# A change to a kernel

A Trainium2 kernel in raw Bass. Each change is traced through the code before it is run; then its result is given, and at the end why.

## The inputs

From the reference program:

~~~python
D_MODEL = 1024
BATCH = 1
SEQ = 256
DEPTH = 2
EPS = 1e-5
HEAD_DIM = 64
SSD_HEADS = 8
SSD_WIDTH = SSD_HEADS * HEAD_DIM
SSD_GROUPS = 2
SSD_STATE = 128
SSD_CHUNK = 128
CONV_K = 4
XBC_WIDTH = SSD_WIDTH + 2 * SSD_GROUPS * SSD_STATE
MOBA_HEADS = 4
MOBA_WIDTH = MOBA_HEADS * HEAD_DIM
MOBA_BLOCK = 256
MOBA_TOPK = 3
MOBA_QBLOCK = 64
SWA_HEADS = 4
SWA_KV_HEADS = 2
SWA_WIDTH = SWA_HEADS * HEAD_DIM
SWA_KV_WIDTH = SWA_KV_HEADS * HEAD_DIM
SWA_WINDOW = 128
SWA_BLOCK = 128
MIX_WIDTH = SSD_WIDTH + MOBA_WIDTH + SWA_WIDTH
N_IN = SSD_WIDTH + XBC_WIDTH + SSD_HEADS + 3 * MOBA_WIDTH + SWA_WIDTH + 2 * SWA_KV_WIDTH
PEER_HEADS = 8
PEER_TOPK = 16
PEER_NKEYS = 128
PEER_EXPERTS = PEER_NKEYS * PEER_NKEYS
PEER_DKEY = 256
PEER_HALF = PEER_DKEY // 2
PEER_CHUNK = 128
NSA_HEADS = 8
NSA_HEAD_DIM = 64
NSA_KV_HEADS = 2
NSA_GROUP = NSA_HEADS // NSA_KV_HEADS
NSA_WIDTH = NSA_HEADS * NSA_HEAD_DIM
KV_WIDTH = NSA_KV_HEADS * NSA_HEAD_DIM
CMP_LEN = 32
CMP_STRIDE = 16
def setup_inputs(seed=0):
    out = dict(first_inputs(seed))
    for name, value in second_inputs(seed + 1).items():
        if name != "x":
            out[name + "_2"] = value
    return out
def setup_inputs(seed=0):
    import zlib
    import numpy as np
    out = dict(_drawn_inputs(seed))
    spreads = {}
    factors = {'norm2_g': 2.884,
     'conv_b': 4.935,
     'ssd_norm_g': 3.953,
     'moba_norm_g': 4.514,
     'swa_sinks': 3.444,
     'swa_norm_g': 4.372,
     'ffn1_pre_g_2': 2.911,
     'ffn1_post_g_2': 3.714,
     'nsa_out_g_2': 3.427,
     'ret_gn_g_2': 6.096,
     'mix_post_g_2': 3.098,
     'xa_pre_g_2': 3.483,
     'xa_post_g_2': 3.343,
     'ffn2_pre_g_2': 5.3,
     'ffn2_post_g_2': 7.359}
    for name, (base, spread) in spreads.items():
        noise = np.random.default_rng([zlib.crc32(name.encode()), seed]).standard_normal(out[name].shape)
        drawn = base * np.exp(spread * noise) if base else spread * noise
        out[name] = __import__('jax').numpy.asarray(drawn.astype(out[name].dtype))
    for name, factor in factors.items():
        out[name] = (out[name] * factor).astype(out[name].dtype)
    return out
~~~

## The kernel

This version passes the check below. Parts that the changes do not touch are left out, as marked.

~~~python
from contextlib import ExitStack
import concourse.bass as bass
import numpy as np
from concourse import mybir
F32 = mybir.dt.float32
F32R = mybir.dt.float32r
U32 = mybir.dt.uint32
ALU = mybir.AluOpType
ACT = mybir.ActivationFunctionType
AX = mybir.AxisListType
P = 128
DEPTH = 2
D = 1024
T = 256
TT = T // P
KC = D // P
NBLK = 512
TILE = KC * NBLK
RING = 4
EXPERTS = 2048
NEG = -1e30
LOWEST = -3.0e38
HD = 64
SSD_H = 8
SSD_W = SSD_H * HD
ATT_H = 4
PH, PK, NKEYS = 8, 16, 128
HALF = NKEYS // 2
TURNS = HALF // 4
GROUPS = T // 8
EPS1, EPS2 = 1e-5, 1e-6
D_FF = 2816
FC = D_FF // P
NSA_H, NSA_G = 8, 2
NCMP = (T - 32) // 16 + 1
JP = 16
RH = 4
XH = 4
C_ID, C_STRICT, C_KEEP, C_CAUS, C_BAND, C_IOTA, C_END = np.cumsum([0, 128, 128, 384, 256, 384, 128]).tolist()
R1 = dict(zip(["n1", "n2", "ssd", "moba", "swa", "dtb", "alog", "dsk", "sink", "end"],
              np.cumsum([0, D, D, SSD_W, 256, 256, 8, 8, 8, 4]).tolist()))
K1 = dict(zip(["cw", "cb", "k1", "k2", "end"], np.cumsum([0, 32, 8, 128, 128]).tolist()))
R2 = dict(zip(["f1", "mix", "xa", "f2", "nsa", "ret", "end"], np.cumsum([0, D, D, D, D, 512, 512]).tolist()))
K2 = dict(zip(["f1", "mix", "xa", "mem", "f2", "pe", "w2", "end"], np.cumsum([0, 8, 8, 8, 8, 8, 32, 256]).tolist()))
C2 = dict(zip(["alibi", "cbias", "cmask", "bmask", "ret", "end"],
              np.cumsum([0, NSA_H * 384, 240, 240, 4, RH * 384]).tolist()))
class Plan:
    def __init__(self, banks_before, tiles_before):
        self.bank_base = banks_before
        self.tile_base = tiles_before
        self.count = [0] * 8
        self.next = 0
        self.fills = {}
        self.tiles = {}
    def fill(self, name, n, bank=None, times=1):
        for i in range(n):
            b = self.next if bank is None else bank + i
            if bank is None:
                self.next = (b + 1) % 8
            self.fills[name, i] = (b, self.count[b])
            self.count[b] += times
    def tile(self, name, n):
        for i in range(n):
            self.tiles[name, i] = len(self.tiles)
def plan_first():
    p = Plan([0] * 8, 0)
    p.tile("ada", 12)
    p.tile("win", 6)
    p.tile("wout", 2)
    p.tile("wq", 4)
    p.fill("ada", 12)
    p.fill("hT", 4)
    p.fill("win", 12)
# ... lines 74 to 90 left out
    for hf in range(2):
# ... lines 92 to 94 left out
        p.fill(f"U{hf}", 2, bank=0, times=TURNS)
    p.per_slot = len(p.tiles) // RING
    assert len(p.tiles) % RING == 0
    return p
def plan_second(first):
    p = Plan([DEPTH * c for c in first.count], DEPTH * first.per_slot)
    for f in ("f1", "f2"):
        if f == "f2":
            p.tile("nin", 8)
            p.tile("cw1", 2)
            p.tile("nout", 2)
            p.tile("xk", 2)
            p.tile("xv", 2)
            p.tile("xq", 2)
            p.tile("xo", 2)
# ... lines 110 to 135 left out
        p.tile(f + "gu", 12)
        p.tile(f + "d", 6)
        p.fill(f + "T", 4)
        p.fill(f + "gu", 22)
        p.fill(f + "d", 4)
    p.per_slot = len(p.tiles) // RING
    assert len(p.tiles) % RING == 0
    return p
class At:
    def __init__(self, plan, l, banks_filled, banks_emptied, tiles_landed, tiles_used, ps, ring):
        self.plan, self.l = plan, l
        self.bf, self.be, self.tl, self.tu = banks_filled, banks_emptied, tiles_landed, tiles_used
        self.ps, self.ring = ps, ring
    def bank(self, name, i=0):
        return self.ps[:, self.plan.fills[name, i][0], :]
    def _use(self, name, i, it):
        b, n = self.plan.fills[name, i]
        return b, self.l * self.plan.count[b] + it + (self.plan.bank_base[b] + n)
    def free(self, name, i=0, it=0):
        b, n = self._use(name, i, it)
        return self.be[b], n + 1
    def filled(self, name, i=0, it=0):
        b, n = self._use(name, i, it)
        return self.bf[b], n + 1
    def emptied(self, name, i=0, it=0):
        b, n = self._use(name, i, it)
        return self.be[b], n + 2
    def fill_sem(self, name, i=0):
        return self.bf[self.plan.fills[name, i][0]]
    def empty_sem(self, name, i=0):
        return self.be[self.plan.fills[name, i][0]]
    def _tile(self, name, i, it):
        n = self.plan.tiles[name, i]
        return n % RING, self.l * self.plan.per_slot + it + (self.plan.tile_base + n // RING)
    def tile(self, name, i):
        return self.ring[:, self.plan.tiles[name, i] % RING, :]
    def landed(self, name, i):
        s, n = self._tile(name, i, 0)
        return self.tl[s], 16 * n + 16
    def slot_free(self, name, i):
        s, n = self._tile(name, i, 0)
        return self.tu[s], n + 1
    def used_sem(self, name, i):
        return self.tu[self.plan.tiles[name, i] % RING]
    def land_sem(self, name, i):
        return self.tl[self.plan.tiles[name, i] % RING]
    def slot_over(self, slot):
        return self.tu[slot], self.l * self.plan.per_slot + (self.plan.tile_base + self.plan.per_slot + 1)
class Experts:
    def __init__(self, l, hf, it, landed, parted, used, upper_ready):
        self.turn = l * (2 * TURNS) + it + TURNS * hf
        self._landed, self._parted, self._used, self._upper = landed, parted, used, upper_ready
    def landed(self, r):
        return self._landed[r], 16 * self.turn + 16
    def raw_free(self, r):
        return self._parted[r], 2 * self.turn + 1
    def parted(self, r):
        return self._parted[r], 2 * self.turn + 3
    def split_free(self, r):
        return self._used[r % 2], 2 * self.turn + (r // 2 + 1)
    def used_sem(self, r):
        return self._used[r % 2]
    def upper(self, r):
        return self._upper, 4 * self.turn + (r + 1)
def column(ap, n):
    a = ap.shape[1]
    return ap.rearrange("p (a o) -> p a o", o=1).broadcast_to([ap.shape[0], a, n])
def row(ap, n):
    a = ap.shape[1]
    return ap.rearrange("p (o a) -> p o a", o=1).broadcast_to([ap.shape[0], n, a])
def two_mixers_and_peer_then_nsa_retention_memory(nc, a, out):
    first = plan_first()
    mid = Plan([DEPTH * c for c in first.count], 0)
    mid.fill("mT", 4)
    second = plan_second(first)
    second.bank_base = [b + c for b, c in zip(second.bank_base, mid.count)]
    ctx = ExitStack()
    with ctx:
        def sb(name, n, dt=F32):
            return ctx.enter_context(nc.sbuf_tensor(name, [P, n], dt))
        def sem(name):
            return ctx.enter_context(nc.semaphore(name))
        ring_at = -(-nc.sbuf_base // 32) * 32
        ring = ctx.enter_context(nc.sbuf_tensor("weights", [P, RING, TILE], F32))
# ... lines 220 to 222 left out
        mod_at = -(-nc.sbuf_base // 32) * 32
        mod = sb("mod", 6 * D)
        x = ctx.enter_context(nc.sbuf_tensor("x_res", [P, TT, D], F32))
        h_at = -(-nc.sbuf_base // 32) * 32
        h = ctx.enter_context(nc.sbuf_tensor("h", [P, TT, D], F32))
        hT = ctx.enter_context(nc.sbuf_tensor("hT", [P, KC, T], F32))
# ... lines 229 to 232 left out
        ps = ctx.enter_context(nc.psum_tensor("ps", [P, 8, NBLK], F32))
        banks_filled = [sem(f"bank{b}_filled") for b in range(8)]
        banks_emptied = [sem(f"bank{b}_emptied") for b in range(8)]
        tiles_landed = [sem(f"slot{s}_landed") for s in range(RING)]
        tiles_used = [sem(f"slot{s}_used") for s in range(RING)]
        experts_landed = [sem(f"experts{r}_landed") for r in range(4)]
        experts_parted = [sem(f"experts{r}_parted") for r in range(4)]
        experts_used = [sem(f"parts{s}_used") for s in range(2)]
        upper_ready = sem("upper_ready")
        signals = {}
        def S(name):
            if name not in signals:
                signals[name] = sem(name)
            return signals[name]
        def at(plan, l):
            return At(plan, l, banks_filled, banks_emptied, tiles_landed, tiles_used, ps, ring)
        def experts(l, hf, it):
            return Experts(l, hf, it, experts_landed, experts_parted, experts_used, upper_ready)
        ident = cst[:, C_ID:C_ID + P]
        strict = cst[:, C_STRICT:C_STRICT + P]
        keep = cst[:, C_KEEP:C_KEEP + 384]
        tri, tri_ones, ones = keep[:, 0:P], keep[:, 0:2 * P], keep[:, P:2 * P]
        caus = cst[:, C_CAUS:C_CAUS + 384]
        band = cst[:, C_BAND:C_BAND + 384]
        zeros = caus[:, P:2 * P]
        iota = cst[:, C_IOTA:C_IOTA + P]
        def view(buf, at_, n, pat=None, **kw):
            v = buf[:, at_:at_ + n]
            return v.rearrange(pat, **kw) if pat else v
# ... lines 262 to 293 left out
        ET = view(scr, 3840, 768, "p (a t) -> p a t", a=3)
        G = view(work, 0, 16384, "p (t i) -> p t i", i=HALF)
        marks = view(scr, 4608, 1024, "p (b t i) -> p b t i", b=2, t=8)
        gact = view(scr, 5120, 1024, "p (u c t) -> p u c t", u=2, c=2)
        def parts_at(name, shape, at_):
            return nc.alloc_sbuf_tensor_at(name, shape, F32R, offset=at_)
        raw = ring[:, 0:2, :].rearrange("p s (r n) -> p (s r) n", r=2)
        upper = parts_at("experts_upper", [P, 2, EXPERTS], ring_at + 4 * 2 * TILE)
        lower = parts_at("experts_lower", [P, 2, EXPERTS], ring_at + 4 * 3 * TILE)
        hT_up = parts_at("hT_upper", [P, KC, T], mod_at)
        hT_lo = parts_at("hT_lower", [P, KC, T], mod_at + 4 * KC * T)
        hotA = parts_at("first_key", [P, 2, 8, P], h_at)
        hotB = parts_at("second_key_gate", [P, 2, 2, 4 * P], scr_at)
# ... lines 307 to 313 left out
        Z = view(work, 1024, 1024, "p (c t) -> p c t", c=4)
# ... lines 315 to 322 left out
        PT = view(work, 11760, 3072, "p (h n) -> p h n", h=NSA_H)
        retm = view(work, 14832, RH * 384, "p (h n) -> p h n", h=RH)
        memnT = view(scr, 0, 2048, "p (c t) -> p c t", c=KC)
        tmpB = view(scr, 2048, 1024, "p (b n) -> p b n", b=2)
        onsa = view(scr, 3072, 1024, "p (a n) -> p a n", a=TT)
        hidc = view(scr, 4096, 512)
        hidcT = view(scr, 4608, 128)
        hidrep = view(scr, 4736, 512, "p (k g n) -> p k g n", k=2, g=2)
        kcT = view(scr, 5248, 32)
        vcbd = view(scr, 5280, 512, "p (g r d) -> p g r d", g=2, r=4)
        cS = view(scr, 5792, 240)
        cPad = view(mod, R2["end"] + 484, 512)
        cPT = view(scr, 3072, 512)
        memT = view(work, 0, 2048, "p (c t) -> p c t", c=KC)
        qx = view(work, 2048, 2048, "p (c t) -> p c t", c=KC)
        kx = view(work, 4096, 2048, "p (c t) -> p c t", c=KC)
        vx = view(work, 6144, 2048, "p (a n) -> p a n", a=TT)
        Px = view(work, 8192, 2048, "p (h n) -> p h n", h=XH)
        PTx = view(work, 10240, 2048, "p (h n) -> p h n", h=XH)
        alibi = view(rowp, 0, 3072, "p (h n) -> p h n", h=NSA_H)
        rS = hT[:, 0:6, :].rearrange("p c t -> p (c t)").rearrange("p (h n) -> p h n", h=RH)
        SS, RR, RS = st[:, 0:8], st[:, 8:16], st[:, 16:24]
        def stat(i, n):
            return st[:, i:i + n]
        def halves(i, n):
            return st[:, i:i + TT * n].rearrange("p (a n) -> p a n", a=TT)
        cT = stat(300, 8)
        craw = stat(308, 8)
        block = ctx.enter_context(nc.Block())
        def two_groups_before(k, hf, b, it):
            return k.filled(f"G{hf}", b + 2, it - 1) if b < 2 else k.filled(f"G{hf}", b - 2, it)
        def lower_part(eng, r, c):
            return eng.tensor_tensor(lower[:, r % 2, c], raw[:, r, c], upper[:, r % 2, c].bitcast(F32), ALU.subtract)\
                .then_inc(experts_parted[r], 1)
        @block.sync
        def _(sp):
            def load(k, name, i, src):
                sp.wait_ge(*k.slot_free(name, i))
                sp.dma_start(k.tile(name, i), src).then_inc(k.land_sem(name, i), 16)
            def experts_over(e):
                for r in range(4):
                    sp.wait_ge(*e.raw_free(r))
                for r in range(2):
                    sp.wait_ge(*e.split_free(r))
                sp.sem_inc(S("held"), 1)
            with sp.Fori(0, DEPTH) as l:
                k = at(first, l)
                experts_over(experts(l, 0, 0))
                for (name, i), n in first.tiles.items():
                    load(k, name, i, a["stream1"][bass.ds(l, 1), n].rearrange("o p n -> p (o n)"))
                sp.wait_ge(*k.slot_over(0))
                sp.wait_ge(*k.slot_over(1))
                sp.sem_inc(S("held"), 1)
                for hf in range(2):
                    with sp.Fori(0, TURNS) as it:
                        e = experts(l, hf, it)
                        for r in range(4):
                            sp.wait_ge(*e.raw_free(r))
                            src = a["experts"][bass.ds(l, 1), bass.ds(it * 4 + (4 * TURNS * hf + r), 1)]
                            sp.dma_start(raw[:, r, :], src.rearrange("o q p n -> p (o q n)"))\
                                .then_inc(experts_landed[r], 16)
            experts_over(experts(DEPTH, 0, 0))
            with sp.Fori(0, DEPTH) as l:
                k = at(second, l)
                for (name, i), n in second.tiles.items():
                    load(k, name, i, a["stream2"][bass.ds(l, 1), n].rearrange("o p n -> p (o n)"))
            sp.wait_ge(S("second_done"), DEPTH + 1)
            sp.dma_start(out[0].rearrange("(a p) n -> p a n", a=TT), x[:, :, :]).then_inc(S("stored"), 16)
            sp.wait_ge(S("stored"), 16)
        @block.gpsimd
        def _(g):
            for b in range(8):
                g.sem_inc(banks_emptied[b], 1)
            for s in range(RING):
                g.sem_inc(tiles_used[s], 1)
            g.sem_inc(S("first_done"), 1)
            g.sem_inc(S("second_done"), 1)
            for r in range(4):
                g.sem_inc(experts_parted[r], 1)
            for s in range(2):
                g.sem_inc(experts_used[s], 1)
            with g.Fori(0, DEPTH) as l:
                k = at(first, l)
                g.wait_ge(S("hT_up"), l + 1)
                g.tensor_tensor(hT_lo[:, :, :], hT[:, :, :], hT_up[:, :, :].bitcast(F32), ALU.subtract)\
                    .then_inc(S("hT_lo"), 1)
                for hf in range(2):
                    with g.Fori(0, GROUPS // 4) as it:
                        for b in range(4):
                            g.wait_ge(S("marked"), l * 64 + it * 4 + (32 * hf + b + 1))
                            t8 = bass.ds(it * 32 + 8 * b, 8)
                            for part, gates in enumerate((g_up[:, :].bitcast(F32), g_lo)):
                                m = g.tensor_tensor(hotB[:, b % 2, part, :].rearrange("p (t i) -> p t i", t=8),
                                                    marks[:, b % 2, :, :], column(gates[:, t8], HALF), ALU.mult)
                            m.then_inc(S("hotB"), 1)
                    with g.Fori(0, TURNS) as it:
                        e = experts(l, hf, it)
                        for r in range(4):
                            g.wait_ge(*e.upper(r))
                            lower_part(g, r, slice(EXPERTS // 2, EXPERTS))
        @block.tensor
        def _(pe):
            mm = nc.tensor.matmul
            def transposes(k, name, src):
                for i in range(4):
                    pe.wait_ge(*k.free(name, i))
                    for j in range(4):
                        c, t = 2 * i + j // 2, j % 2
                        m = nc.tensor.transpose(k.bank(name, i)[:, j * P:(j + 1) * P],
                                                src[:, t, c * P:(c + 1) * P], ident)
                    m.then_inc(k.fill_sem(name, i), 1)
            def by_token(k, name, tile, fill, cols=NBLK, w=None, src=hT):
                pe.wait_ge(*k.landed(name, tile))
                w = k.tile(name, tile).rearrange("p (c n) -> p c n", c=KC)
                for t in range(TT):
                    pe.wait_ge(*k.free(name, fill + t))
                    for c in range(KC):
                        m = mm(k.bank(name, fill + t)[:, 0:cols], src[:, c, t * P:(t + 1) * P], w[:, c, 0:cols],
                               start=(c == 0), stop=(c == KC - 1))
                    if t == TT - 1:
                        m.then_inc(k.fill_sem(name, fill + t), 1)
                    else:
                        m.then_inc(k.fill_sem(name, fill + t), 1)
                pe.drain().then_inc(k.used_sem(name, tile), 1)
            def by_feature(k, name, tile, fill, chunks=4, src=hT):
                pe.wait_ge(*k.landed(name, tile))
                w = k.tile(name, tile).rearrange("p (c n) -> p c n", c=KC)
                for j in range(chunks // 2):
                    pe.wait_ge(*k.free(name, fill + j))
                    for e in range(2):
                        for c in range(KC):
                            m = mm(k.bank(name, fill + j)[:, e * T:(e + 1) * T],
                                   w[:, c, (2 * j + e) * P:(2 * j + e + 1) * P], src[:, c, :],
                                   start=(c == 0), stop=(c == KC - 1), skip_group_check=True)
                    m.then_inc(k.fill_sem(name, fill + j), 1)
                pe.drain().then_inc(k.used_sem(name, tile), 1)
            def scores(k, name, i, q, kt):
                pe.wait_ge(*k.free(name, i))
                b = k.bank(name, i)
                mm(b[:, 0:P], q[:, 0:P], kt[:, 0:P], start=True, stop=True, skip_group_check=True)
                mm(b[:, P:3 * P], q[:, P:T], kt, start=True, stop=True, skip_group_check=True)\
                    .then_inc(k.fill_sem(name, i), 1)
            def turn(k, name, i, src):
                pe.wait_ge(*k.free(name, i))
                for j in range(3):
                    m = nc.tensor.transpose(k.bank(name, i)[:, j * P:(j + 1) * P], src[:, j * P:(j + 1) * P], ident)
                m.then_inc(k.fill_sem(name, i), 1)
            def three_blocks(b0, b1, pt, v0, v1, start=True):
                mm(b0, pt[:, 0:P], v0, start=start, stop=True, skip_group_check=True)
                mm(b1, pt[:, P:2 * P], v0, start=start, stop=False, skip_group_check=True)
                return mm(b1, pt[:, 2 * P:3 * P], v1, start=False, stop=True, skip_group_check=True)
            pe.wait_ge(S("const_in"), 16)
            with pe.Fori(0, DEPTH) as l:
                k = at(first, l)
                for i in range(12):
                    pe.wait_ge(S("ada_acc"), l * 12 + (i + 1))
                    pe.wait_ge(*k.free("ada", i))
                    mm(k.bank("ada", i), ones, mod[:, i * NBLK:(i + 1) * NBLK], start=True, stop=True)\
                        .then_inc(k.fill_sem("ada", i), 1)
                pe.wait_ge(S("h1"), l + 1)
                transposes(k, "hT", h)
                for i in range(4):
                    pe.wait_ge(*k.emptied("hT", i))
                by_token(k, "win", 0, 0)
                for i in range(1, 5):
                    by_feature(k, "win", i, 2 * i)
                by_token(k, "win", 5, 10, cols=392)
                pe.wait_ge(*k.emptied("win", 6))
                pe.wait_ge(*k.emptied("win", 7))
                for i in range(ATT_H):
                    q0 = HD * (i % 2)
                    scores(k, "mS", i, mqk[q0:q0 + HD, i // 2, :], mqk[q0:q0 + HD, 2 + i // 2, :])
                pe.wait_ge(*k.emptied("win", 8))
                pe.wait_ge(*k.emptied("win", 9))
                for i in range(ATT_H):
                    q0 = HD * (i % 2)
                    scores(k, "sS", i, sqk[q0:q0 + HD, i // 2, :], sqk[q0:q0 + HD, 2 + i // 2, :])
                pe.wait_ge(S("conv_silu"), l + 1)
                for t in range(TT):
                    pe.wait_ge(*k.free("xs", t))
                    for c in range(4):
                        m = nc.tensor.transpose(k.bank("xs", t)[:, c * P:(c + 1) * P],
                                                conv[:, c, t * P:(t + 1) * P], ident)
                    m.then_inc(k.fill_sem("xs", t), 1)
                for g_ in range(2):
                    pe.wait_ge(*k.free("cb", g_))
                    b = k.bank("cb", g_)
                    mm(b[:, 0:T], conv[:, 4 + g_, 0:P], conv[:, 6 + g_, :], start=True, stop=True,
                       skip_group_check=True)
                    mm(b[:, T:3 * P], conv[:, 4 + g_, P:T], conv[:, 6 + g_, P:T], start=True, stop=True,
                       skip_group_check=True).then_inc(k.fill_sem("cb", g_), 1)
                pe.wait_ge(S("mexp"), l + 1)
                for i in range(ATT_H):
                    turn(k, "mPT", i, mP[:, i, :])
                pe.wait_ge(*k.free("mO"))
                pe.wait_ge(*k.emptied("win", 10))
                pe.wait_ge(*k.emptied("win", 11))
                for i in range(ATT_H):
                    pe.wait_ge(*k.emptied("mPT", i))
# ... lines 522 to 536 left out
                def seg(i):
                    name, j = ("seg01", i) if i < 2 else ("seg", i - 2)
                    pe.wait_ge(S("seg_in"), l * SSD_H + (i + 1))
                    pe.wait_ge(*k.free(name, j))
                    b = k.bank(name, j)
                    mm(b[:, 0:T], Aseg[:, i % 2, 0:P], tri_ones, start=True, stop=False, skip_group_check=True)
                    mm(b[:, P:T], Aseg[:, i % 2, 2 * P:3 * P], tri, start=False, stop=True, skip_group_check=True)
                    mm(b[:, T:3 * P], Aseg[:, i % 2, P:2 * P], tri, start=True, stop=True, skip_group_check=True)\
                        .then_inc(k.fill_sem(name, j), 1)
                def ssd_y(i):
                    pe.wait_ge(S("m_ssd"), l * SSD_H + (i + 1))
                    c = slice(i * HD, (i + 1) * HD)
                    three_blocks(k.bank("y", 0)[:, c], k.bank("y", 1)[:, c], Mssd[:, i % 4, :],
                                 xdt[:, 0, c], xdt[:, 1, c]).then_inc(S("y_head"), 1)
# ... lines 551 to 574 left out
                for i in range(8):
                    t, hp = i // 4, i % 4
                    pe.wait_ge(*k.free("s", i))
                    for j in range(4):
                        c = 4 * hp + j
                        key = colp[:, K1["k1" if j % 2 == 0 else "k2"]:][:, 0:P]
                        m = mm(k.bank("s", i)[:, j * P:(j + 1) * P], qT[:, c, t * P:(t + 1) * P], key,
                               start=True, stop=True, skip_group_check=True)
                    m.then_inc(k.fill_sem("s", i), 1)
# ... lines 584 to 590 left out
                for hf in range(2):
                    with pe.Fori(0, 8) as it:
                        for b in range(4):
# ... lines 594 to 596 left out
                            for t in range(8):
                                for part in range(2):
                                    m = mm(k.bank(f"G{hf}", b)[:, t * HALF:(t + 1) * HALF], hotA[:, b % 2, t, :],
                                           hotB[:, b % 2, part, t * HALF:(t + 1) * HALF], start=(part == 0),
                                           stop=(part == 1), skip_group_check=True)
                            m.then_inc(k.fill_sem(f"G{hf}", b), 1)
                    if hf == 0:
                        for i in range(4):
                            pe.wait_ge(*k.free("acc", i))
                            mm(k.bank("acc", i), zeros, cst[:, 0:NBLK], start=True, stop=False,
                               skip_group_check=True)
                    if hf == 0:
                        pe.wait_ge(S("hT_lo"), l + 1)
                        pe.sem_inc(S("held"), 1)
                    with pe.Fori(0, TURNS) as it:
                        x_ = experts(l, hf, it)
                        for u in range(2):
                            pe.wait_ge(*x_.parted(u))
                            pe.wait_ge(*k.free(f"U{hf}", u, it))
                            for e in range(2):
                                for p_, (w, src) in enumerate(((upper, hT_up), (upper, hT_lo), (lower, hT_up))):
                                    w = w[:, u, :].rearrange("p (c n) -> p c n", c=KC)
                                    for c in range(KC):
                                        m = mm(k.bank(f"U{hf}", u)[:, e * T:(e + 1) * T],
                                               w[:, c, e * P:(e + 1) * P], src[:, c, :],
                                               start=(p_ == 0 and c == 0), stop=(p_ == 2 and c == KC - 1),
                                               skip_group_check=True)
                            m.then_inc(k.fill_sem(f"U{hf}", u), 1)
                            pe.drain().then_inc(x_.used_sem(u), 1)
                        for u in range(2):
                            pe.wait_ge(*x_.parted(2 + u))
                            pe.wait_ge(S("gated"), l * 64 + it * 2 + (32 * hf + u + 1))
                            for w, src in ((upper, hid_up), (upper, hid_lo), (lower, hid_up)):
                                w = w[:, u, :].rearrange("p (c n) -> p c n", c=2)
                                for c in range(2):
                                    for t in range(TT):
                                        for dh in range(2):
                                            m = mm(k.bank("acc", 2 * t + dh), src[:, u, c, t * P:(t + 1) * P],
                                                   w[:, c, dh * NBLK:(dh + 1) * NBLK], start=False, stop=False,
                                                   skip_group_check=True)
                            m.then_inc(x_.used_sem(2 + u), 1)
                for i in range(4):
                    mm(k.bank("acc", i)[:, 0:2], zeros, cst[:, 0:2], start=False, stop=True,
                       skip_group_check=True).then_inc(k.fill_sem("acc", i), 1)
            pe.wait_ge(S("memn"), 1)
            transposes(at(mid, 0), "mT", h)
            with pe.Fori(0, DEPTH) as l:
                k = at(second, l)
                def ffn(f, n):
# ... lines 646 to 655 left out
                    for nb in range(2):
                        for t in range(TT):
                            pe.wait_ge(*k.free(f + "d", 2 * nb + t))
                        for kg in range(3):
                            pe.wait_ge(*k.landed(f + "d", 3 * nb + kg))
                            w = k.tile(f + "d", 3 * nb + kg).rearrange("p (c n) -> p c n", c=KC)
                            for t in range(TT):
                                for c in range(min(KC, FC - kg * KC)):
                                    cc = kg * KC + c
                                    m = mm(k.bank(f + "d", 2 * nb + t), hidT[:, cc, t * P:(t + 1) * P], w[:, c, :],
                                           start=(cc == 0), stop=(cc == FC - 1))
                                if kg == 2:
                                    m.then_inc(k.fill_sem(f + "d", 2 * nb + t), 1)
                            pe.drain().then_inc(k.used_sem(f + "d", 3 * nb + kg), 1)
                ffn("f1", 0)
                pe.wait_ge(S("pre2"), l * 4 + 2)
# ... lines 672 to 681 left out
                for s in range(2):
                    pe.wait_ge(*k.landed("cw1", s))
                    w = k.tile("cw1", s).rearrange("p (j n) -> p j n", j=JP)
                    for j in range(JP):
                        m = mm(k.bank("hid")[0:30, s * T:(s + 1) * T], Zp[:, s, j, :], w[:, j, :],
                               start=(j == 0), stop=(j == JP - 1), skip_group_check=True)
                    if s == 1:
                        m.then_inc(k.fill_sem("hid"), 1)
                    pe.drain().then_inc(k.used_sem("cw1", s), 1)
                pe.wait_ge(*k.free("hidT"))
                pe.wait_ge(*k.emptied("hid"))
# ... lines 693 to 725 left out
                def all_scores(name, c0):
                    for i in range(NSA_H):
                        q0 = HD * (i % 2)
                        scores(k, name, i, qn[q0:q0 + HD, i // 2, :], kk[q0:q0 + HD, c0 + i // 4, :])
# ... lines 730 to 825 left out
        def _(act):
            f = nc.scalar.activation
            def root(tag, value):
                act.wait_ge(S(tag + "_inv_var"), value)
                f(RS, RR, ACT.Sqrt).then_inc(S(tag + "_rstd"), 1)
            def take(k, name, i, dst, func=ACT.Copy, src=None, **kw):
                act.wait_ge(*k.filled(name, i))
                f(dst, k.bank(name, i) if src is None else src, func, **kw).then_inc(k.empty_sem(name, i), 1)
            def softmax_exp(buf, heads, neg, total, ready, value, done):
                act.wait_ge(S(ready), value)
                for i in range(heads):
                    for t in range(TT):
                        s = buf[:, i, 0:P] if t == 0 else buf[:, i, P:3 * P]
                        j = t * heads + i
                        m = f(s, s, ACT.Exp, bias=st[:, neg + j:neg + j + 1], accum_out=st[:, total + j:total + j + 1])
                m.then_inc(S(done), 1)
# ... lines 842 to 844 left out
            act.wait_ge(S("c_in"), 16)
            f(cT, craw, ACT.Silu).then_inc(S("cond"), 1)
            with act.Fori(0, DEPTH) as l:
                k = at(first, l)
                act.wait_ge(S("first_done"), l + 1)
                act.dma_start(rowp[:, :], a["row1"][bass.ds(l, 1), :].broadcast_to([P, R1["end"]]))\
                    .then_inc(S("par1_in"), 16)
                act.dma_start(colp[:, 0:K1["end"]], a["col1"][bass.ds(l, 1)].rearrange("o p n -> p (o n)"))\
                    .then_inc(S("par1_in"), 16)
                act.wait_ge(S("mod_zero"), l + 1)
                act.dma_start(mod[0:1, :], a["ada_b"][bass.ds(l, 1), :]).then_inc(S("mod_bias"), 16)
                for i in range(12):
                    take(k, "ada", i, mod[:, i * NBLK:(i + 1) * NBLK])
                act.wait_ge(S("par1_in"), l * 32 + 32)
                f(stat(168, 8), rowp[:, R1["alog"]:R1["alog"] + 8], ACT.Exp).then_inc(S("exp_a"), 1)
# ... lines 860 to 900 left out
                for hf in range(2):
# ... lines 902 to 911 left out
                    with act.Fori(0, TURNS) as it:
                        e = experts(l, hf, it)
                        for r in range(4):
                            act.wait_ge(*e.landed(r))
                            act.wait_ge(*e.split_free(r))
                            f(upper[:, r % 2, :], raw[:, r, :], ACT.Copy).then_inc(upper_ready, 1)
                            if r >= 2:
                                u = r - 2
                                act.wait_ge(*k.filled(f"U{hf}", u, it))
                                f(gact[:, u, :, :], k.bank(f"U{hf}", u), ACT.Gelu).then_inc(k.empty_sem(f"U{hf}", u), 1)
            act.wait_ge(S("first_done"), DEPTH + 1)
            act.dma_start(h[:, :, :], a["mem"][0].rearrange("(a p) n -> p a n", a=TT)).then_inc(S("mem_in"), 16)
            act.dma_start(mod[:, 0:D], a["final_g"].rearrange("(o n) -> o n", o=1).broadcast_to([P, D]))\
                .then_inc(S("fin_in"), 16)
            act.dma_start(rowp[:, 0:3072], a["const2"][:, 0:3072]).then_inc(S("const2_in"), 16)
            act.dma_start(work[:, 14832:14832 + 1536], a["const2"][:, C2["ret"]:C2["end"]])\
                .then_inc(S("const2_in"), 16)
            act.dma_start(mod[:, R2["end"]:R2["end"] + 484], a["const2"][:, C2["cbias"]:C2["ret"]])\
                .then_inc(S("const2_in"), 16)
            root("mid", 1)
            root("mid", 2)
            k = at(mid, 0)
            for i in (1, 3):
                take(k, "mT", i, memnT[:, 2 * i:2 * i + 2, :])
            with act.Fori(0, DEPTH) as l:
                k = at(second, l)
                act.wait_ge(S("second_done"), l + 1)
                act.wait_ge(S("mid_done"), 1)
                act.dma_start(mod[:, 0:R2["end"]], a["row2"][bass.ds(l, 1), :].broadcast_to([P, R2["end"]]))\
                    .then_inc(S("par2_in"), 16)
                act.dma_start(colp[:, 0:K2["end"]], a["col2"][bass.ds(l, 1)].rearrange("o p n -> p (o n)"))\
                    .then_inc(S("par2_in"), 16)
                def ffn(name, r):
# ... lines 945 to 953 left out
                    for i in range(4):
                        take(k, name + "d", i, h[:, i % 2, (i // 2) * NBLK:(i // 2 + 1) * NBLK])
                    root("two", l * 10 + (r + 1))
                ffn("f1", 1)
# ... lines 958 to 987 left out
                for i in range(4):
                    take(k, "nout", i, h[:, i % 2, (i // 2) * NBLK:(i // 2 + 1) * NBLK])
                root("two", l * 10 + 6)
                root("two", l * 10 + 7)
                for i in range(4):
                    take(k, "xk", i, kx[:, 2 * i:2 * i + 2, :])
                for i in range(4):
                    take(k, "xv", i, vx[:, i % 2, (i // 2) * NBLK:(i // 2 + 1) * NBLK])
                for i in range(4):
                    take(k, "xq", i, qx[:, 2 * i:2 * i + 2, :], scale=(2 * P) ** -0.5)
# ... lines 998 to 1006 left out
                for i in range(4):
                    take(k, "xo", i, h[:, i % 2, (i // 2) * NBLK:(i // 2 + 1) * NBLK])
                root("two", l * 10 + 8)
                ffn("f2", 9)
        @block.vector
        def _(v):
            def mean_squares(parts, n):
                for j, (src, junk) in enumerate(parts):
                    v.tensor_tensor_reduce(out=junk, in0=src, in1=src, scale=1.0 / n[j], scalar=0.0, op0=ALU.mult,
                                           op1=ALU.add, accum_out=SS[:, j:j + 1])
            def rstd(tag, value, eps):
                v.drain()
                v.tensor_scalar(RR, SS, eps, None, ALU.add)
                v.drain()
                v.reciprocal(RR, RR).then_inc(S(tag + "_inv_var"), 1)
                v.wait_ge(S(tag + "_rstd"), value)
            def take(k, name, i, dst, src=None, scale=1.0):
                v.wait_ge(*k.filled(name, i))
                v.tensor_scalar(dst, k.bank(name, i) if src is None else src, scale, None, ALU.mult)\
                    .then_inc(k.empty_sem(name, i), 1)
            def masked_max(k, name, i, bias, buf, heads, top):
                v.wait_ge(*k.filled(name, i))
                v.sem_inc(S("held"), 1)
                for t in range(TT):
                    c = slice(0, P) if t == 0 else slice(P, 3 * P)
                    j = top + t * heads + i
                    m = v.tensor_tensor_reduce(out=buf[:, i, c], in0=k.bank(name, i)[:, c], in1=bias[:, c],
                                               scale=1.0, scalar=LOWEST, op0=ALU.add, op1=ALU.max,
                                               accum_out=st[:, j:j + 1])
                m.then_inc(k.empty_sem(name, i), 1)
            v.wait_ge(S("const_in"), 16)
            v.wait_ge(S("x_in"), 16)
            v.wait_ge(S("cond"), 1)
            v.memset(SS, 1.0)
            v.memset(RS, 1.0)
            v.drain()
            with v.Fori(0, DEPTH) as l:
                k = at(first, l)
                v.drain()
                v.memset(mod[:, :], 0.0).then_inc(S("mod_zero"), 1)
                v.memset(xpad[:, :, 0:3], 0.0).then_inc(S("xpad0"), 1)
                v.wait_ge(S("mod_bias"), l * 16 + 16)
                for i in range(12):
                    v.wait_ge(*k.landed("ada", i))
                    w = k.tile("ada", i).rearrange("p (c n) -> p c n", c=KC)
                    acc = mod[:, i * NBLK:(i + 1) * NBLK]
                    for c in range(KC):
                        if c:
                            v.drain()
                        m = v.scalar_tensor_tensor(out=acc, in0=w[:, c, :], scalar=cT[:, c:c + 1], in1=acc,
                                                   op0=ALU.mult, op1=ALU.add)
                    m.then_inc(S("ada_acc"), 1)
                    v.drain().then_inc(k.used_sem("ada", i), 1)
                def ada_norm(g0, shift, value, signal):
                    mean_squares([(x[:, t, :], h[:, t, :]) for t in range(TT)], [D] * TT)
                    rstd("one", value, EPS1)
                    for t in range(TT):
                        v.scalar_tensor_tensor(out=h[:, t, :], in0=x[:, t, :], scalar=RS[:, t:t + 1],
                                               in1=rowp[:, g0:g0 + D], op0=ALU.mult, op1=ALU.mult)
                    v.drain()
                    for t in range(TT):
                        v.scalar_tensor_tensor(out=h[:, t, :], in0=mod[:, shift + D:shift + 2 * D], scalar=1.0,
                                               in1=h[:, t, :], op0=ALU.add, op1=ALU.mult)
                    v.drain()
                    for t in range(TT):
                        m = v.tensor_tensor(h[:, t, :], h[:, t, :], mod[:, shift:shift + D], ALU.add)
                    m.then_inc(S(signal), 1)
                v.wait_ge(S("par1_in"), l * 32 + 32)
                for i in range(12):
                    v.wait_ge(*k.emptied("ada", i))
                ada_norm(R1["n1"], 0, l * 3 + 1, "h1")
                for i in (0, 2):
                    take(k, "hT", i, hT[:, 2 * i:2 * i + 2, :])
                for i in range(4):
                    v.wait_ge(*k.emptied("win", 2 + i))
                for tap in range(4):
                    if tap:
                        v.drain()
                    for c in range(8):
                        w = colp[:, K1["cw"] + 4 * c + tap:][:, 0:1]
                        if tap == 0:
                            m = v.tensor_scalar(conv[:, c, :], xpad[:, c, 0:T], w,
                                                colp[:, K1["cb"] + c:K1["cb"] + c + 1], ALU.mult, ALU.add)
                        else:
                            m = v.scalar_tensor_tensor(out=conv[:, c, :], in0=xpad[:, c, tap:tap + T], scalar=w,
                                                       in1=conv[:, c, :], op0=ALU.mult, op1=ALU.add)
                m.then_inc(S("conv"), 1)
                take(k, "win", 6, mqk[:, 0:2, :], scale=HD ** -0.5)
                take(k, "win", 7, mqk[:, 2:4, :])
                take(k, "win", 8, sqk[:, 0:2, :], scale=HD ** -0.5)
                take(k, "win", 9, sqk[:, 2:4, :])
                for t in range(TT):
# ... lines 1099 to 1152 left out
                def seg_in(i):
                    if i >= 2:
                        v.wait_ge(*k.filled("seg01" if i < 4 else "seg", i - 2 if i < 4 else i - 4))
                    b = Aseg[:, i % 2, :]
                    v.tensor_scalar(b[:, 0:P], strict, stat(152 + i, 1), None, ALU.mult)
                    v.tensor_scalar(b[:, P:2 * P], strict, stat(160 + i, 1), None, ALU.mult)
                    v.tensor_scalar(b[:, 2 * P:3 * P], ones, stat(160 + i, 1), None, ALU.mult)\
                        .then_inc(S("seg_in"), 1)
                seg_in(0)
# ... lines 1162 to 1207 left out
                def add_gated(name, gate0, bank_of):
                    for i in range(4):
                        nb, t = bank_of(i)
                        c = slice(nb * NBLK, (nb + 1) * NBLK)
                        v.drain()
                        v.wait_ge(*k.filled(name, i))
                        v.tensor_tensor(tmpA[:, i % 2, :], k.bank(name, i), mod[:, gate0:][:, c], ALU.mult)\
                            .then_inc(k.empty_sem(name, i), 1)
                        v.drain()
                        v.tensor_tensor(x[:, t, c], x[:, t, c], tmpA[:, i % 2, :], ALU.add)
                    v.drain()
# ... lines 1219 to 1250 left out
                best_16(16, cand, sc_c, Vc, Cu)
                v.tensor_tensor(gate, Vc[:, :, :], Vc[:, :, 0:1].broadcast_to([P, 16, PK]), ALU.subtract)\
                    .then_inc(S("gmax"), 1)
                v.tensor_single_scalar(Cd[:, 0, :], Cu.rearrange("p g k -> p (g k)"), 4, ALU.logical_shift_right)
# ... lines 1255 to 1282 left out
                for hf in range(2):
                    if hf == 1:
                        for r in range(2):
                            v.wait_ge(*experts(l, 1, 0).split_free(r))
                        v.sem_inc(S("held"), 1)
                    with v.Fori(0, 8) as it:
# ... lines 1289 to 1336 left out
                def pre_norm(value, n):
                    mean_squares([(x[:, t, :], h[:, t, :]) for t in range(TT)], [D] * TT)
                    rstd("two", value, EPS2)
                    for t in range(TT):
                        m = v.tensor_scalar(h[:, t, :], x[:, t, :], RS[:, t:t + 1], None, ALU.mult)
                    m.then_inc(S("pre2"), 1)
                def gains(name, g0):
                    for i in range(4):
                        v.wait_ge(*k.filled(name, i))
                        for e in range(2):
                            c = 2 * i + e
                            m = v.tensor_scalar(hT[:, c, :], k.bank(name, i)[:, e * T:(e + 1) * T],
                                                colp[:, g0 + c:g0 + c + 1], None, ALU.mult)
                        m.then_inc(k.empty_sem(name, i), 1)
# ... lines 1351 to 1430 left out
                def maxima(name, top, signal):
                    for i in range(NSA_H):
                        masked_max(k, name, i, alibi[:, i, :], sA, NSA_H, top)
                    v.drain()
                    v.tensor_scalar(stat(top + 16, 16), stat(top, 16), -1.0, None, ALU.mult).then_inc(S(signal), 1)
# ... lines 1436 to 1542 left out
def constants_first():
    i = np.arange(P)
    s, t = i[:, None], i[None, :]
    c = np.zeros((P, C_END), np.float32)
    c[:, C_ID:C_STRICT] = s == t
    c[:, C_STRICT:C_KEEP] = s > t
    c[:, C_KEEP:C_CAUS] = np.concatenate([s <= t, s < P + t, s <= t], 1)
    ok = s >= t
    c[:, C_CAUS:C_CAUS + 384] = np.where(np.concatenate([ok, s >= t - P, ok], 1), 0.0, NEG)
    c[:, C_BAND:C_BAND + 384] = np.where(np.concatenate([ok, t > s, ok], 1), 0.0, NEG)
    c[:, C_IOTA:C_END] = t
    return c
# ... lines 1555 to 1578 left out
def weight_tiles(w, rows=D):
    kk, n = w.shape
    kg, nb = -(-kk // D), -(-n // NBLK)
    full = np.zeros((kg * D, nb * NBLK), w.dtype)
    full[:kk, :n] = w
    return full.reshape(kg, KC, P, nb, NBLK).transpose(3, 0, 2, 1, 4).reshape(nb * kg, P, TILE)
def twice(w, n):
    return np.concatenate([w[:, HD * (j // 2):HD * (j // 2 + 1)] for j in range(2 * n)], 1)
def kernel(**inputs):
# ... lines 1588 to 1591 left out
    experts, stream1, stream2, row1, col1, row2, col2 = [], [], [], [], [], [], []
# ... lines 1593 to 1633 left out
    aps = {n: nc.dram_tensor("in_" + n, v.shape, F32, kind="ExternalInput").ap() for n, v in arrays.items()}
    out = nc.dram_tensor("out", (1, T, D), F32, kind="ExternalOutput").ap()
# ... lines 1636 to 1639 left out
~~~

## The check

Each version is built for the chip and then run in the instruction-level simulator with its race detector on. The run must end, and the outputs must be finite and agree with the reference within bounds. A version can fail by a data race, a semaphore race, a deadlock, NaN or inf, wrong values, a read of memory that it has not written, or a refusal by the build. The simulator fills memory that was never written with NaN and refuses most reads of bytes that still belong to an earlier tile. The race detector takes semaphore waits and drains, with what follows from them, as order. Queue order serves between TensorE's matmuls and transposes, except in the row-tile case below; on another engine it does not order a compute instruction's write after an earlier compute instruction's read, whatever the distance. It also counts as data races, when nothing orders them, two engines on one PSUM bank and 32-partition quadrant, reads included; two matmuls from different row tiles of one tiling mode into one bank and quadrant; and two Pool instructions in which different Q7 cores both read or both write the same 16 partitions, the cores being counted from each operand's start partition. A wait on an engine's compute instruction covers its earlier compute instructions. Most reads of SBUF or PSUM bytes last written under another tensor's name are refused, padding included.

## Change 1, to the kernel above

~~~diff
--- before.py
+++ after.py
@@ -17,6 +17,7 @@
 NBLK = 512
 TILE = KC * NBLK
 RING = 4
+ADA_DVE = 4
 EXPERTS = 2048
 NEG = -1e30
 LOWEST = -3.0e38
@@ -359,16 +360,18 @@
             def load(k, name, i, src):
                 sp.wait_ge(*k.slot_free(name, i))
                 sp.dma_start(k.tile(name, i), src).then_inc(k.land_sem(name, i), 16)
-            def experts_over(e):
-                for r in range(4):
-                    sp.wait_ge(*e.raw_free(r))
-                for r in range(2):
-                    sp.wait_ge(*e.split_free(r))
+            def experts_over(e, slot):
+                if slot < 2:
+                    sp.wait_ge(*e.raw_free(2 * slot))
+                    sp.wait_ge(*e.raw_free(2 * slot + 1))
+                elif slot < RING:
+                    sp.wait_ge(*e.split_free(slot - 2))
                 sp.sem_inc(S("held"), 1)
             with sp.Fori(0, DEPTH) as l:
                 k = at(first, l)
-                experts_over(experts(l, 0, 0))
+                e = experts(l, 0, 0)
                 for (name, i), n in first.tiles.items():
+                    experts_over(e, n)
                     load(k, name, i, a["stream1"][bass.ds(l, 1), n].rearrange("o p n -> p (o n)"))
                 sp.wait_ge(*k.slot_over(0))
                 sp.wait_ge(*k.slot_over(1))
@@ -381,7 +384,9 @@
                             src = a["experts"][bass.ds(l, 1), bass.ds(it * 4 + (4 * TURNS * hf + r), 1)]
                             sp.dma_start(raw[:, r, :], src.rearrange("o q p n -> p (o q n)"))\
                                 .then_inc(experts_landed[r], 16)
-            experts_over(experts(DEPTH, 0, 0))
+            e = experts(DEPTH, 0, 0)
+            for n in range(RING):
+                experts_over(e, n)
             with sp.Fori(0, DEPTH) as l:
                 k = at(second, l)
                 for (name, i), n in second.tiles.items():
@@ -472,13 +477,20 @@
                 mm(b1, pt[:, P:2 * P], v0, start=start, stop=False, skip_group_check=True)
                 return mm(b1, pt[:, 2 * P:3 * P], v1, start=False, stop=True, skip_group_check=True)
             pe.wait_ge(S("const_in"), 16)
+            pe.wait_ge(S("cond"), 1)
             with pe.Fori(0, DEPTH) as l:
                 k = at(first, l)
                 for i in range(12):
+                    pe.wait_ge(*k.landed("ada", i))
+                    pe.wait_ge(*k.free("ada", i))
+                    w = k.tile("ada", i).rearrange("p (c n) -> p c n", c=KC)
+                    for c in range(ADA_DVE, KC):
+                        mm(k.bank("ada", i), cT[:, c:c + 1].broadcast_to([P, P]), w[:, c, :], start=(c == ADA_DVE),
+                           stop=False)
                     pe.wait_ge(S("ada_acc"), l * 12 + (i + 1))
-                    pe.wait_ge(*k.free("ada", i))
-                    mm(k.bank("ada", i), ones, mod[:, i * NBLK:(i + 1) * NBLK], start=True, stop=True)\
+                    mm(k.bank("ada", i), ones, mod[:, i * NBLK:(i + 1) * NBLK], start=False, stop=True)\
                         .then_inc(k.fill_sem("ada", i), 1)
+                    pe.drain().then_inc(k.used_sem("ada", i), 1)
                 pe.wait_ge(S("h1"), l + 1)
                 transposes(k, "hT", h)
                 for i in range(4):
@@ -1050,13 +1062,12 @@
                     v.wait_ge(*k.landed("ada", i))
                     w = k.tile("ada", i).rearrange("p (c n) -> p c n", c=KC)
                     acc = mod[:, i * NBLK:(i + 1) * NBLK]
-                    for c in range(KC):
+                    for c in range(ADA_DVE):
                         if c:
                             v.drain()
                         m = v.scalar_tensor_tensor(out=acc, in0=w[:, c, :], scalar=cT[:, c:c + 1], in1=acc,
                                                    op0=ALU.mult, op1=ALU.add)
                     m.then_inc(S("ada_acc"), 1)
-                    v.drain().then_inc(k.used_sem("ada", i), 1)
                 def ada_norm(g0, shift, value, signal):
                     mean_squares([(x[:, t, :], h[:, t, :]) for t in range(TT)], [D] * TT)
                     rstd("one", value, EPS1)
~~~

### Trace

1. Hunks in order.
 - Constant `ADA_DVE = 4` is added.
 - `experts_over(e, slot)` now waits per ring slot: slot 0 takes `raw_free(0)`, `raw_free(1)`; slot 1 takes `raw_free(2)`, `raw_free(3)`; slot 2 takes `split_free(0)`; slot 3 takes `split_free(1)`; it then increments `held`.
 - SP calls it before each stream-1 tile `n` instead of once per layer.
 - The hand-over to the second phase calls it for n = 0..3 before any stream-2 load.
 - PE waits on `cond`, then for each ada tile waits `landed` and `free`, multiplies chunks 4..7 with a broadcast `cT` column into the ada bank, adds the `ones` matmul over `mod`, and drains into `used_sem`.
 - DVE does chunks 0..3 only, and its drain into `used_sem` is removed.

2. PE ada operands. `cT[:, c:c+1].broadcast_to([P, P])` is a stationary [128,128] with a free step of 0, partitions from dim 0; the moving operand `w[:, c, :]` is [128,512] F32; the output is one 2 KiB bank. The Trainium skill's tensor-engine page limits moving to 128×512 and output to one bank, and both hold. It states no bar on a zero step there. `cT` is written by the Silu activation, which increments `cond`; the new `pe.wait_ge(S("cond"), 1)` orders that read.

3. Ada values. For output row m, chunks 4..7 give the sum over p of cT[p,c]·w[p,c,n], equal for every m. DVE leaves bias in row 0 plus chunks 0..3 in `mod`, and the `ones` matmul sums that over partitions. Start is set at c = 4 only, the last matmul has `start=False, stop=True`, and nothing else on PE comes between in that bank. The sum equals the old one up to rounding.

4. Does moving `used_sem` from DVE to PE let SP overwrite a tile that DVE still reads? PE's drain follows `pe.wait_ge(S("ada_acc"), l * 12 + (i + 1))`, and DVE increments `ada_acc` on its fourth instruction for the tile; the wait covers the earlier three. The drain also covers PE's own reads of `w`. One increment per tile remains, so the counts hold: tile 4 in layer 0 needs tu[0] ≥ 2, being 1 initial and 1 from tile 0.

5. Could PE and DVE stall each other? Tile i lands without either; DVE needs only `landed`, PE needs `landed`, the free bank and `ada_acc`. For i = 8, bank 0 needs ACT's `take` of ada 0, which needs only PE's fill of i = 0. No cycle. The removed DVE drain separated tile i from tile i+1, but these write different `mod` columns, and `rstd` later drains; before the first `ada_norm` DVE additionally waits on every `emptied("ada", i)`. ACT's write over `mod` follows the PE read through `filled`.

6. Ring layout against expert buffers. TILE = 8·512 = 4096 floats. `raw` lies over slots 0 and 1, r = 0,1 in slot 0 and r = 2,3 in slot 1. `upper` is `[P, 2, EXPERTS]` = 2·2048 = 4096 words at `ring_at + 4 * 2 * TILE`, thus all of slot 2. `lower` likewise is all of slot 3. Each of slots 2 and 3 therefore holds both u = 0 and u = 1, whereas `split_free(r)` is indexed by `r % 2`, i.e. by u, not by upper versus lower.

7. Slots 0 and 1. With TURNS = 64/4 = 16, there are 32 turns per layer, so at l = 1 `turn` = 32 and `raw_free(r)` asks parted[r] ≥ 65. Initial 1 plus 2 per turn (the gpsimd half is printed; the other increment comes from a use of `lower_part` in left-out DVE lines) is 65 after the last turn. Each slot's two r values are both waited for, so raw reads are over before tiles 0 and 1 load.

8. Layer 0, slots 2 and 3: turn = 0, the waits ask used[0] ≥ 1 and used[1] ≥ 1, met by gpsimd's initial increments. No expert access precedes them, so nothing can clash.

9. Layer 1, tile 2, slot 2: `split_free(0)` asks used[0] ≥ 2·32 + 1 = 65. Per turn, PE gives used[0] two increments: the drain after the U matmuls of u = 0, and `m.then_inc(x_.used_sem(2 + u), 1)` for u = 0 (index 2 % 2 = 0). So 65 comes with the last accumulation matmul of u = 0 in the last turn of hf = 1.
 What does PE still have to do then? For u = 1 it waits `parted(3)` and `gated`, then runs 3·2·2·2 = 24 matmuls. Of these, 16 have `w = upper[:, 1, :]` as moving operand, in slot 2. Their end is told by used[1] reaching 65, which SP waits for only before tile 3.

10. Does another wait before the tile 2 load cover those reads? `slot_free("ada", 2)` asks tu[2] ≥ per_slot + 1, counted by stream-1 tiles used before the expert phase; later tile users belong to layer 1. `raw_free(3)`, passed for tile 1, shows parted[3] complete, so ACT's write of `upper[:, 1]` and the subtracts reading it are over. That is precisely what PE's u = 1 matmuls themselves wait for; it comes before them, not after. `landed` and `held` give SP nothing. The loop itself has no printed SP wait on `first_done` or on acc fills. So no line closes it: `sp.dma_start(k.tile("ada", 2), ...)` writes all 4096 words of slot 2, including the second half that PE is reading.

11. Timing supports it as well: tiles 0 and 1 wait only on parted, which is complete by the r = 3 split, and the tile 2 load is issued as soon as used[0] reaches 65, just when PE starts on u = 1. The DMA may also finish late, but an ordering detector needs no overlap: the write and the reads have no chain between them.

12. Tile 3 over `lower`: SP has passed used[0] ≥ 65 and then waits used[1] ≥ 65, so both halves are covered. The hand-over after layer 1 waits all four slots before any stream-2 load, so it closes too. The fault is confined to slot 2 at l = 1.

13. Weighing: the ada split to PE is sound in operands, sums and semaphore counts. The per-slot wait confuses u with upper/lower, leaving the layer-1 load of tile 2 unordered with PE's last reads of `upper[:, 1]`. This holds on every schedule, and wrong numbers would only be a consequence of it. The expected first failure is a data race in SBUF between the SP DMA and TensorE.

Verdict before the run: it fails with a data race (chance of passing: 4 in 100).

### Result

The version failed with a data race.

~~~text
RaceCondition: Single-core race (core 0)
WRITE(weights) without proper synchronization with prior op READ(experts_upper_49) which is PE instruction #6213, but this WRITE is only synchronized with PE instructions through #6202. The current op is SDMA packets on HWDGE queue of SP (qSPDynamicHW) engines 0,1,2,3,4,5,6,7,8,9,10,11,12,13,14,15 (#154 on engine 0).
Prior Instruction I-2534 :  PE Matmult out=[dt.float32@ps_set+3072:[[4096, 128], [1, 512]]] in=[dt.float32r@experts_upper_49_set+2048:[[4096, 128], [1, 512]], dt.float32r@hidden_lower_57_set+640:[[1024, 128], [1, 128]]] start_tensor_calc=False stop_tensor_calc=False tile_size=(128, 128) tile_position=(0, 0) 
Current Instruction I-101 :  SP DMACopy out=[dt.float32@weights_set+8192:[[16384, 128], [1, 4096]], R64[SP_bcreg0_lo:SP_bcreg0_hi]] in=[dt.float32@in_stream1_set:R[SP_tmp_99][[4096, 128], [1, 4096]], R64[SP_bcreg0_lo:SP_bcreg0_hi]] queue=qSPDynamicHW mode=Copy oob_is_err=True cce_op=AluOpType.bypass single_packet=False ant_dge_precooked=True  update:S[slot2_landed]+=16
~~~

## Trying a fix

Steps 9 and 10 found this fault. DMA I-101 writes `weights` at float 8192, which is slot 2 (2 * 4096), while `experts_upper_49` is read by PE matmult I-2534 at offset 2048, its u = 1 half. SP is synchronized with PE only through #6202, not #6213.

~~~diff
--- before.py
+++ after.py
@@ -366,5 +366,6 @@
                     sp.wait_ge(*e.raw_free(2 * slot + 1))
                 elif slot < RING:
-                    sp.wait_ge(*e.split_free(slot - 2))
+                    sp.wait_ge(*e.split_free(0))
+                    sp.wait_ge(*e.split_free(1))
                 sp.sem_inc(S("held"), 1)
             with sp.Fori(0, DEPTH) as l:
~~~

Tiles 2 and 3 now wait for both used counts to reach 65, so PE's last reads of both halves of `upper` and `lower` precede either load. Slots 0 and 1 keep their own waits. PE reaches these counts without any layer-1 tile, so no deadlock arises, and no count changes. The remaining risk is a fault of layer 1 hidden behind this one, in the earlier PE matmuls or the removed DVE drain; it looks small. Chance of passing: 90 in 100.

The patched version passed the check.

The run confirms that the wait on `split_free(1)` cures the race; the patched version was not run on a chip. For tile 3 the patch adds no order, since SP has passed both counts before tile 2. It gives up the overlap of tile 2's load with the last u = 1 matmuls, including the 8 on `lower`. Tiles 0 and 1 keep their early start. No other printed place needs mending.

## Why change 1 failed

A load may overwrite a slot only when it is ordered after every earlier read and write of that slot's bytes. `split_free(r)` counts by u, and both expert buffers hold both u, so for slot 2 `split_free(0)` alone is not enough: it leaves out PE's last u = 1 reads, and no other wait of SP before tile 2's load covers them. The rule comes from the message and the code. Before the change, one call of `experts_over` waited for both counts before any load. A chip could be harmed too: the Trainium skill's page "Trainium Architecture — The Big Picture" says engines synchronize only through semaphores, so the DMA may overwrite weights that PE has yet to read (not run).

The trace in hindsight. Steps 6, 9 and 10 decided it, and their counts 65, 24 and 16 recompute correctly.

Step 11 is false in "tiles 0 and 1 wait only on parted": `load` also waits on `slot_free`, already met there through `slot_over`. Its "issued as soon as used[0] reaches 65" also omits parted[3] ≥ 65, waited for before tile 1, which may come later. Step 5 is false in "Tile i lands without either": from tile 4 on, `slot_free` waits for PE's drain of tile i − 4, which itself follows DVE's `ada_acc`. In layer 1, tiles 0 to 3 also wait for PE's work of layer 0. These dependences point only to earlier work, so there is still no cycle. None of these touches the finding.

Step 7 rests on DVE increments in left-out lines. The patched version settles, for the simulator, the doubts on the broadcast `cT` operand and the ada sums.

To carry over. When one wait for all buffers is split per ring slot, check what the semaphore counts: if it is indexed by half (u) and a slot holds both halves, its load needs every half's count, unless another wait already orders it after that half's last access.
